# A change to a kernel

A Trainium2 kernel in raw Bass for eight cores. Each change is traced through the code before it is run; then its result is given, and at the end why.

## The inputs

From the reference program:

~~~python
D_MODEL = 1024
BATCH = 8
SEQ = 2048
DEPTH = 2
DEC_BATCH = 128
DEC_SEQ = 8
PAST_LEN = 16384
PAGE_SIZE = 128
LRU_WIDTH = 3 * D_MODEL // 2
LRU_BLOCKS = 8
LRU_BLOCK = LRU_WIDTH // LRU_BLOCKS
LRU_CONV = 4
LRU_C = 8.0
GLA_HEADS = 4
GLA_DK = D_MODEL // (2 * GLA_HEADS)
GLA_DV = D_MODEL // GLA_HEADS
GLA_RANK = 16
GLA_TAU = 16.0
GLA_CHUNK = 64
D_FF = ((8 * D_MODEL // 3 + 127) // 128) * 128
FFN_CONV = 3
NORM_EPS = 1e-6
IN_SIZES = (LRU_WIDTH, LRU_WIDTH, GLA_HEADS * GLA_DK, GLA_HEADS * GLA_DK, GLA_HEADS * GLA_DV,
            GLA_HEADS * GLA_DV, GLA_RANK, D_MODEL, D_MODEL)
N_IN = sum(IN_SIZES)
kernel_name = "hybrid_rglru_gla_convffn_adaln_step"
def setup_inputs(seed: int = 0) -> dict:
    key = jax.random.key(seed)
    ks = iter(jax.random.split(key, 40))
    f32 = jnp.float32
    def nrm(shape, scale=1.0):
        return jax.random.normal(next(ks), shape, f32) * scale
    D = D_MODEL
    a0 = jax.random.uniform(next(ks), (DEPTH, LRU_WIDTH), f32, 0.9, 0.999)
    s = a0 ** (1.0 / LRU_C)
    lam = jnp.log(s) - jnp.log1p(-s)
    return {
        'x_prompt': nrm((BATCH, SEQ, D)),
        'x_sample': nrm((DEC_BATCH, DEC_SEQ, D)),
        'c_prompt': nrm((BATCH, D)),
        'c_sample': nrm((DEC_BATCH, D)),
        'state_lru_h': nrm((DEPTH, DEC_BATCH, LRU_WIDTH)),
        'state_lru_conv': nrm((DEPTH, DEC_BATCH, LRU_CONV - 1, LRU_WIDTH)),
        'state_gla': nrm((DEPTH, DEC_BATCH, GLA_HEADS, GLA_DK, GLA_DV)),
        'state_ffn_conv': nrm((DEPTH, DEC_BATCH, FFN_CONV - 1, D_FF)),
        'ada_w': nrm((DEPTH, D, 6 * D), 0.3 * D ** -0.5),
        'ada_b': nrm((DEPTH, 6 * D), 0.01),
        'norm_mix_g': 1.0 + nrm((DEPTH, D), 0.02),
        'norm_ffn_g': 1.0 + nrm((DEPTH, D), 0.02),
        'w_in': nrm((DEPTH, D, N_IN), D ** -0.5),
        'lru_conv_w': nrm((DEPTH, LRU_CONV, LRU_WIDTH), LRU_CONV ** -0.5),
        'lru_conv_b': nrm((DEPTH, LRU_WIDTH), 0.01),
        'lru_wa': nrm((DEPTH, LRU_BLOCKS, LRU_BLOCK, LRU_BLOCK), LRU_BLOCK ** -0.5),
        'lru_ba': nrm((DEPTH, LRU_WIDTH), 0.01),
        'lru_wx': nrm((DEPTH, LRU_BLOCKS, LRU_BLOCK, LRU_BLOCK), LRU_BLOCK ** -0.5),
        'lru_bx': nrm((DEPTH, LRU_WIDTH), 0.01),
        'lru_lambda': lam,
        'gla_w_lr': nrm((DEPTH, GLA_RANK, GLA_HEADS * GLA_DK), GLA_RANK ** -0.5),
        'gla_b_lr': nrm((DEPTH, GLA_HEADS * GLA_DK), 0.01),
        'gla_norm_g': 1.0 + nrm((DEPTH, GLA_DV), 0.02),
        'w_branch_a': nrm((DEPTH, LRU_WIDTH, D), LRU_WIDTH ** -0.5),
        'w_branch_b': nrm((DEPTH, GLA_HEADS * GLA_DV, D), (GLA_HEADS * GLA_DV) ** -0.5),
        'w_out': nrm((DEPTH, D, D), D ** -0.5),
        'ffn_w_up': nrm((DEPTH, D, 2 * D_FF), D ** -0.5),
        'ffn_conv_w': nrm((DEPTH, FFN_CONV, D_FF), FFN_CONV ** -0.5),
        'ffn_conv_b': nrm((DEPTH, D_FF), 0.01),
        'ffn_w_down': nrm((DEPTH, D_FF, D), D_FF ** -0.5),
        'final_norm_g': 1.0 + nrm((D,), 0.02),
    }
~~~

## The kernel

This version passes the check below. Parts that the changes do not touch are left out, as marked.

~~~python
import numpy as np
from contextlib import ExitStack
import concourse.bass as bass
import concourse.mybir as mybir
from concourse.bass_utils import run_bass_kernel_spmd
F32 = mybir.dt.float32
BF16 = mybir.dt.bfloat16
AF = mybir.ActivationFunctionType
ALU = mybir.AluOpType
MUL, ADD = ALU.mult, ALU.add
NCORES = 8
D = 1024
# ... lines 13 to 18 left out
V_ADAB, V_GMIX, V_GFFN, V_LCW, V_LCB, V_LBA, V_LBX, V_LLAM, V_BLR, V_FCW, V_FCB, V_GFIN, NV = \
    0, 48, 56, 64, 112, 124, 136, 148, 160, 164, 230, 252, 260
GROUPS = [(0, 6, False), (6, 6, False), (12, 4, True)]
# ... lines 22 to 24 left out
BLOCKS = [[(0, 384, 384, 0), (384, 384, 384, 0)],
          [(0, 384, 384, 0), (384, 384, 384, 0)],
          [(0, 256, 256, 0), (256, 384, 256, 128)]]
GN = [768, 768, 640]
# ... lines 29 to 31 left out
    for g3 in range(4):
# ... lines 33 to 41 left out
class Sig:
# ... lines 43 to 47 left out
    def up(self, *key):
        assert key not in self.now, key
        self.n += self.step
        self.now[key] = self.n
        return self.sem, self.step
    def mark(self, *key):
        self.now[key] = self.n
    def at(self, *key):
        if self.book.final:
            return self.sem, self.known[key]
        return self.sem, self.step
class Ring:
    def __init__(self, tiles):
        self.tiles, self.i, self.free, self.place, self.was = tiles, 0, [None] * len(tiles), {}, {}
# ... lines 62 to 67 left out
        self.was[key] = self.free[i]
        self.free[i] = (sig, done)
    def of(self, *key):
        return self.tiles[self.place[key]]
    def before(self, *key):
        was = self.was[key]
        return was and was[0].at(*was[1])
class Banks:
# ... lines 76 to 78 left out
    def take(self, name, key, sig, *done):
        nums = self.RANGES[name]
        i = self.i.get(name, 0)
        self.i[name] = i + 1
        return self.take_bank(nums[i % len(nums)], key, sig, *done)
    def take_bank(self, i, key, sig, *done):
        was, self.free[i] = self.free[i], (sig, done)
        self.place[key] = i
        return self.tiles[i], was and was[0].at(*was[1])
    def of(self, *key):
        return self.tiles[self.place[key]]
# ... lines 90 to 96 left out
def v3(ap2, t):
    return ap2.rearrange("p (j t) -> p j t", t=t)
# ... lines 99 to 106 left out
def program(book):
# ... lines 108 to 140 left out
    with ExitStack() as ctx:
        def sb(name, shape, dt=F32):
            return ctx.enter_context(nc.sbuf_tensor(name, list(shape), dt))
# ... lines 144 to 150 left out
        U = sb("U", (128, 28 * NMAX), BF16)
        yAT = [U[:, 0:12 * n].rearrange("p (c n) -> p c n", n=n) for n in GN]
# ... lines 153 to 179 left out
        vec = [sb("vecs%d" % l, (128, NV)) for l in range(2)]
# ... lines 181 to 203 left out
        wlr = sb("wlr", (16, 512), BF16)
        lhs_t = smpT[:, 0:192].rearrange("p (c s) -> p c s", s=16)
        lcs_t = smpT[:, 192:768].rearrange("p (c s j) -> p c s j", s=16, j=3)
        ONF = ONB[:, :].bitcast(F32)
        fcs_t = ONF[:, 0:704].rearrange("p (c s j) -> p c s j", s=16, j=2)
# ... lines 209 to 215 stand in the diff
        epsc = sb("epsc", (128, 1))
        banks = Banks([ctx.enter_context(nc.psum_tensor("ps%d" % i, [128, 512], F32))[:, :] for i in range(8)])
        konst = sig("konst")
        in_vec, in_c, in_lri, in_wlr = sig("in_vec", 16), sig("in_c", 16), sig("in_lri", 16), sig("in_wlr", 16)
        in_x = [sig("in_x%d" % k, 16) for k in range(8)]
# ... lines 221 to 232 left out
        gla_pe, gla_act, gla_dve, gla_pool = sig("gla_pe"), sig("gla_act"), sig("gla_dve"), sig("gla_pool")
        lru_pe, lru_act, lru_dve, lru_pool = sig("lru_pe"), sig("lru_act"), sig("lru_dve"), sig("lru_pool")
# ... lines 235 to 237 left out
        def smp(g):
            return GROUPS[g][2]
        def ntile(g):
            return GROUPS[g][1] + (1 if smp(g) else 0)
        def unit(u):
            return u // 2, u % 2
# ... lines 244 to 247 left out
        def og_items(g, u):
            if smp(g):
                return [(4 * (u - 2) + cc, b) for cc in range(4) for b in range(2)] if u in (2, 3) else []
            return [(4 * (u % 2) + cc, u // 2 - 1) for cc in range(4)] if 1 < u < 6 else []
# ... lines 252 to 257 left out
        def tiles_at(g, u):
            return TA[g].get(u, [])
        def next_tile(g, u):
            return TA[g].get(u + 1, [])
# ... lines 262 to 278 left out
        kess, atms, ons, kms, qdms = Ring(kes_t), Ring(atm_t), Ring(on_t), Ring(km_t), Ring(qdm_t)
        s0fs = Ring([(s0f_t[i], s0_in[i], s0_out[i]) for i in range(4)])
        s0bs = Ring(s0b_t)
        Ts, Ms, Is, Gs, XCs = Ring(l_t[0:4]), Ring(l_t[4:8]), Ring(l_t[8:12]), Ring(l_t[12:16] + l_t[22:23]), Ring(l_t[16:22])
        xps = Ring([l_t[23][:, 0:192], l_t[23][:, 192:384]])
# ... lines 284 to 409 left out
        def proj(e, out, wv, col0, src, c0, w, kc=8):
# ... lines 411 to 502 left out
        def pe_mods(e, l, hs, name):
            if hs[0] == 0 and l == 0:
                e.wait_ge(*set_act.at("sc"))
            ps, was = banks.take(name, ("mods", l, hs[0]), mod_dve, l, hs[-1])
# ... lines 507 to 590 left out
        def dve_t(e, l, g, which, b, k):
            At = (A1, A2)[which][l]
            c0, w, pw, sw = BLOCKS[g][b]
# ... lines 594 to 602 left out
            if k == 7:
# ... lines 604 to 606 left out
                for k2 in range(8):
# ... lines 608 to 617 left out
                    e.tensor_tensor(out=v3(hT[:, k2, 3 + c0 + pw:3 + c0 + w], 8), in0=t3, in1=bc3(modT[l][:, 24 * which + k2, 1:17], 8),
                                    op=ADD).then_inc(*nrm_dve.up(l, g, which, "hs", k2))
        def act_h(e, l, g, which, b, k):
            c0, w, pw, sw = BLOCKS[g][b]
# ... lines 622 to 633 left out
        def dve_y(e, g, b, k):
# ... lines 635 to 639 left out
            e.scalar_tensor_tensor(out=xs, in0=xs, scalar=vec[1][:, V_GFIN + k:V_GFIN + k + 1], in1=rs[:, :w],
                                   op0=MUL, op1=MUL).then_inc(*nrm_dve.up(1, g, 2, "y", b, k))
# ... lines 642 to 656 left out
        def pe_lr(e, l, g, b):
# ... lines 658 to 661 left out
            ps, was = banks.take("H", ("lr", l, g, b), gla_act, l, g, "lr", b)
# ... lines 663 to 666 left out
        def pe_lg(e, l, g, b, h):
            c0, w = BLOCKS[g][b][0:2]
            ps, was = banks.take("GH"[1 - b], ("lg", l, g, b, h), gla_act, l, g, "e1", b, h)
# ... lines 670 to 675 left out
        def pe_qk(e, l, g, b, h):
            c0, w = BLOCKS[g][b][0:2]
            for name, freed in (("q", "qd"), ("k", "kd")):
# ... lines 679 to 681 left out
                ps, was = banks.take("GH"[1 - b], (name, l, g, b, h), gla_dve, l, g, freed, b, h)
                wait_if(e, was)
                proj(e, ps, slab_k(t, 8, 512), h * 128, hT, 3 + c0, w).then_inc(*gla_pe.up(l, g, name, b, h))
# ... lines 685 to 722 left out
        def dve_cum(e, l, g, b, h):
# ... lines 724 to 728 left out
            e.tensor_tensor_scan(out=gfs.of("cum", l, g, b, h)[:, :w], data0=Rp[:, :w], data1=gfs.of("e1", l, g, b, h)[:, :w], initial=0.0,
                                 op0=MUL, op1=ADD).then_inc(*gla_dve.up(l, g, "cum", b, h))
        def dve_qk(e, l, g, b, h):
            c0, w, pw, sw = BLOCKS[g][b]
            E1, E2 = gfs.of("E1", l, g, b, h), gfs.of("E2", l, g, b, h)
            e.wait_ge(*gla_act.at(l, g, "E2", b, h))
            e.tensor_copy(out=Dt[:, h, c0 // 128:(c0 + pw) // 128], in_=v3(E1[:, :pw], 128)[:, :, 127]).then_inc(*gla_dve.up(l, g, "Dt", b, h))
            if sw:
                e.tensor_copy(out=Ds[:, h, :], in_=v3(E1[:, pw:w], 8)[:, :, 7]).then_inc(*gla_dve.up(l, g, "Ds", h))
            e.wait_ge(*gla_pe.at(l, g, "q", b, h))
            e.scalar_tensor_tensor(out=QD[g][h][:, c0:c0 + w], in0=banks.of("q", l, g, b, h)[:, :w], scalar=float(DK) ** -0.5, in1=E1[:, :w],
                                   op0=MUL, op1=MUL).then_inc(*gla_dve.up(l, g, "qd", b, h))
            K = banks.of("k", l, g, b, h)
# ... lines 742 to 745 left out
            else:
# ... lines 747 to 749 left out
                e.tensor_tensor(out=e3, in0=e3, in1=bc3(Ds[:, h, :], 8), op=MUL).then_inc(*gla_dve.up(l, g, "E3", h))
                e.wait_ge(*gla_dve.at(l, g, "E3", h))
                e.tensor_tensor(out=kee[:, 128 * h:128 * h + 128], in0=K[:, pw:w], in1=E2[:, pw:w], op=MUL).then_inc(*gla_dve.up(l, g, "kd", b, h))
# ... lines 753 to 760 left out
        def pe_v(e, l, g, s, t):
# ... lines 762 to 765 left out
            ps, was = banks.take("HG"[s], ("v", l, g, s, t), gla_act, l, g, "v", s, t)
            wait_if(e, was)
            for k in range(8):
                mm = e.matmul(ps, lhsT=hT[:, k, 3 + t * 128:3 + (t + 1) * 128], rhs=wv[:, k, :], start=k == 0, stop=k == 7)
# ... lines 770 to 773 left out
        def pe_og(e, l, g, items):
            for (c, b) in items:
# ... lines 776 to 779 left out
                ps, was = banks.take("G", ("og", l, g, c, b), gla_act, l, g, "og", c, b)
                wait_if(e, was)
                proj(e, ps, slab_k(t_, 8, 512), c % 4 * 128, hT, 3 + c0, w).then_inc(*gla_pe.up(l, g, "og", c, b))
# ... lines 783 to 788 left out
        def pe_ta(e, l, g, t):
            cs = slice(t * 128, (t + 1) * 128)
            s_tile = t == GROUPS[g][1]
            AT, was = banks.take("G", ("at", l, g, t), gla_dve, l, g, "atm", t)
            wait_if(e, was)
            KT, was = banks.take("G", ("kt", l, g, t), gla_act, l, g, "kes", t)
            wait_if(e, was)
            for h in range(4):
                src = kee[:, 128 * h:128 * h + 128] if s_tile else KD[g][h][:, cs]
# ... lines 798 to 800 left out
            for h in range(4):
                mm = e.matmul(AT[:, 128 * h:128 * h + 128], lhsT=KD[g][h][:, cs], rhs=QD[g][h][:, cs], start=True, stop=True)
            mm.then_inc(*gla_pe.up(l, g, "at", t))
        def act_kes(e, l, g, t):
            wait_if(e, kess.before(l, g, t))
            e.wait_ge(*gla_pe.at(l, g, "kt", t))
            e.copy(out=kess.of(l, g, t), in_=banks.of("kt", l, g, t)[:, 0:256].bitcast(BF16)).then_inc(*gla_act.up(l, g, "kes", t))
        def dve_atm(e, l, g, t):
            wait_if(e, atms.before(l, g, t))
            e.wait_ge(*gla_pe.at(l, g, "at", t))
# ... lines 811 to 827 stand in the diff
                    O, was = banks.take("G", ("o", l, g, t, h // 2), gla_dve, l, g, "on", t, h + 1)
                    wait_if(e, was)
                osl = O[:, (h % 2) * 256:(h % 2) * 256 + 256]
                e.matmul(osl, lhsT=atm[:, 128 * h:128 * h + 128], rhs=vTM[g][:, t, h * 256:(h + 1) * 256], start=True, stop=False)
                if t > 0:
                    e.wait_ge(*gla_pool.at(l, g, "Sb", t - 1, h))
# ... lines 834 to 842 stand in the diff
                    e.wait_ge(*gla_pool.at(l, g, "Sb", t - 1, h))
                elif g > 0:
# ... lines 845 to 851 stand in the diff
        def pool_Sb(e, l, g, t):
            for h in range(4):
                e.wait_ge(*gla_pe.at(l, g, "o", t, h))
                e.wait_ge(*gla_dve.at(l, g, "S", t, h))
                e.tensor_scalar(out=Sbf[l][:, h, :], in0=S32[l][:, h, :], scalar1=Dt[:, h, t:t + 1], scalar2=None, op0=MUL).then_inc(*gla_pool.up(l, g, "Sb", t, h))
        def act_osq(e, l, g, t):
            po = 12 * (t % 2)
            s_tile = t == GROUPS[g][1]
            if t >= 2:
                e.wait_ge(*gla_dve.at(l, g, "on", t - 2, 3))
# ... lines 862 to 880 left out
        def dve_on(e, l, g, t):
            po = 12 * (t % 2)
            on = ons.of(l, g, t)
            wait_if(e, ons.before(l, g, t))
            e.wait_ge(*gla_act.at(l, g, "ors", t))
            for h in range(4):
                if t == GROUPS[g][1]:
                    O = os_t[h]
                else:
                    O = banks.of("o", l, g, t, h // 2)[:, (h % 2) * 256:(h % 2) * 256 + 256]
                e.scalar_tensor_tensor(out=on[:, h * 256:(h + 1) * 256], in0=O, scalar=ssq[:, po + 8 + h:po + 9 + h], in1=gn[l][:], op0=MUL, op1=MUL).then_inc(*gla_dve.up(l, g, "on", t, h))
        def pe_tn(e, l, g, t):
            on = ons.of(l, g, t)
            done = ("yt", l, g, t), gla_dve, l, g, "yB", t
            yps, was = banks.take("G", *done)
            wait_if(e, was)
            ypv = yps.bitcast(BF16).rearrange("p (c t) -> p c t", t=128)
            e.wait_ge(*gla_dve.at(l, g, "on", t, 3))
# ... lines 899 to 901 left out
        def dve_yB(e, l, g, t):
# ... lines 903 to 906 left out
            e.tensor_tensor(out=yb, in0=ypv, in1=yb, op=MUL).then_inc(*gla_dve.up(l, g, "yB", t))
# ... lines 908 to 922 left out
        def pool_sample(e, l, g, h, steps):
            t = GROUPS[g][1]
            kes = kess.of(l, g, t)
            if h == 0 and 0 in steps:
                e.wait_ge(*gla_act.at(l, g, "kes", t))
            if 0 in steps:
                wait_if(e, kms.before(l, h))
                e.tensor_tensor(out=v3(kms.of(l, h), 128), in0=bcm(kes[:, 128 * h:128 * h + 128], 4), in1=bc3(M4[:], 128),
                                op=MUL).then_inc(*gla_pool.up(l, g, "km", h))
# ... lines 932 to 936 left out
        def pe_sample(e, l, g, h, steps):
            t = GROUPS[g][1]
            atm, km, qdm = atms.of(l, g, t), v3(kms.of(l, h), 128), qdms.of(l, h)
            if 0 in steps:
                if h == 0:
                    e.wait_ge(*gla_dve.at(l, g, "atm", t))
# ... lines 943 to 949 left out
            for q in steps:
# ... lines 951 to 956 left out
                KV, was = banks.take("L", ("kvS", l, h, q), gla_dve, l, g, "Ss", h, q)
# ... lines 958 to 973 left out
        def dve_sample(e, l, g, h, steps):
            for q in steps:
                sf, land, _ = s0fs.of(l, h, q)
                KV = banks.of("kvS", l, h, q)
# ... lines 978 to 984 left out
        def pe_xl(e, l, g, u):
            g3, b = unit(u)
# ... lines 987 to 990 left out
            for ci in range(3):
                ps, was = banks.take("X", ("xl", l, g, u, ci), lru_dve, l, g, "conv", u, ci)
                wait_if(e, was)
                proj(e, ps, tiled_view(t, 0, ci, 8), 0, hT, c0, w + 3).then_inc(*lru_pe.up(l, g, "xl", u, ci))
        def pe_gates(e, l, g, u):
            g3, b = unit(u)
            w = BLOCKS[g][b][1]
            ta, _ = slab("xl%d" % g3, l, g)
            tx, _ = slab("gl%d" % g3, l, g)
            wa = ta[:, 3072:3968].rearrange("p (k n) -> p k n", n=128)
            wx = tx[:, 3072:3968].rearrange("p (k n) -> p k n", n=128)
            e.wait_ge(*lru_pool.at(l, g, "xcb", u, 2))
            for ci in range(3):
                c = 3 * g3 + ci
                prs = [(pi - 7 * g3, k - 3 * g3) for pi, (k, m) in enumerate(LRU_PAIRS) if m == c]
                for name, wv, freed in (("r", wa, "tr"), ("i", wx, "ti")):
                    ps, was = banks.take("L", (name, l, g, u, ci), lru_act, l, g, freed, u, ci)
                    wait_if(e, was)
                    for ii, (pi, k) in enumerate(prs):
                        mm = e.matmul(ps[:, :w], lhsT=wv[:, pi, :], rhs=xbs.of("xcb", l, g, u, k)[:, :w], start=ii == 0, stop=ii == len(prs) - 1)
                    mm.then_inc(*lru_pe.up(l, g, name, u, ci))
        def pe_gl(e, l, g, u, chunks):
            g3, b = unit(u)
            c0, w = BLOCKS[g][b][0:2]
            t, landed_ = slab("gl%d" % g3, l, g)
            if b == 0 and 0 in chunks:
                e.wait_ge(*landed_)
            for ci in chunks:
                ps, was = banks.take("L", ("gl", l, g, u, ci), lru_act, l, g, "ge", u, ci)
                wait_if(e, was)
                proj(e, ps, tiled_view(t, 0, ci, 8), 0, hT, 3 + c0, w).then_inc(*lru_pe.up(l, g, "gl", u, ci))
        def act_xs(e, l, g, u):
            g3, b = unit(u)
            c0, w, pw, sw = BLOCKS[g][b]
            if not sw:
                return
            for ci in range(3):
                c = 3 * g3 + ci
                xp3 = xps.of(l, g, u, ci)[:, 0:176].rearrange("p (j t) -> p j t", t=11)
                wait_if(e, xps.before(l, g, u, ci))
                if u == 1 and ci == 0:
                    e.wait_ge(*in_lc.at("lc", l))
                e.copy(out=xp3[:, :, 0:3], in_=lcs_t[:, c, :, :]).then_inc(*lru_act.up(l, g, "halo", u, ci))
                e.wait_ge(*lru_pe.at(l, g, "xl", u, ci))
# ... lines 1035 to 1068 stand in the diff
                wait_if(e, xbs.before("xcb", l, g, u, ci))
                e.wait_ge(*lru_dve.at(l, g, "tap", u, ci, 2))
                e.tensor_copy(out=xbs.of("xcb", l, g, u, ci)[:, :w], in_=XCs.of(l, g, u, ci)[:, :w]).then_inc(*lru_pool.up(l, g, "xcb", u, ci))
        def act_gelu(e, l, g, u, chunks):
            w = BLOCKS[g][u % 2][1]
            if u == 0 and 0 in chunks:
# ... lines 1075 to 1078 left out
            for ci in chunks:
                wait_if(e, Gs.before(l, g, u, ci))
                e.wait_ge(*lru_pe.at(l, g, "gl", u, ci))
                e.activation(out=Gs.of(l, g, u, ci)[:, :w], in_=banks.of("gl", l, g, u, ci)[:, :w],
                             func=AF.Gelu_apprx_tanh).then_inc(*lru_act.up(l, g, "ge", u, ci))
        def act_tanh(e, l, g, u):
            g3, b = unit(u)
            w = BLOCKS[g][b][1]
            dr = der[l]
            for ci in range(3):
                c = 3 * g3 + ci
                for name, done, ring, col in (("r", "tr", Ts, 28), ("i", "ti", Is, 40)):
# ... lines 1091 to 1094 left out
        def act_exps(e, l, g, u, after=None):
            g3, b = unit(u)
# ... lines 1097 to 1099 left out
            for ci in range(3):
                c = 3 * g3 + ci
                T, M = Ts.of(l, g, u, ci), Ms.of(l, g, u, ci)
                wait_if(e, Ms.before(l, g, u, ci))
                e.activation(out=M[:, :w], in_=T[:, :w], func=AF.Exp, scale=dr[:, 12 + c:13 + c], bias=dr[:, 12 + c:13 + c]).then_inc(*lru_act.up(l, g, "em", u, ci))
                e.wait_ge(*lru_act.at(l, g, "em", u, ci))
                e.activation(out=T[:, :w], in_=T[:, :w], func=AF.Exp, scale=dr[:, c:c + 1], bias=dr[:, c:c + 1]).then_inc(*lru_act.up(l, g, "ea", u, ci))
                if after:
                    after(ci)
        def act_sqrt(e, l, g, u):
            w = BLOCKS[g][u % 2][1]
# ... lines 1111 to 1155 stand in the diff
                pe_ss(e, *prev, 1, 7, 4)
            pe_lr(e, l, g, 0)
            pe_xl(e, l, g, 0)
            pe_heads(e, l, g, 0)
            pe_lr(e, l, g, 1)
            pe_xl(e, l, g, 1)
            for u in range(8):
                pe_gl(e, l, g, u, range(1 if og_items(g, u - 1)[3:] and not smp(g) else 0, 3))
# ... lines 1164 to 1170 stand in the diff
                if 0 < u < 7:
                    pe_xl(e, l, g, u + 1)
                for t in next_tile(g, u):
                    pe_ta(e, l, g, t)
                if u == 0:
# ... lines 1176 to 1178 left out
                elif u == 1:
                    for t in range(ntile(g)):
                        pe_v(e, l, g, 1, t)
                pe_og(e, l, g, og_items(g, u)[:3])
                if mods_br(l, g, u):
# ... lines 1184 to 1189 stand in the diff
                if smp(g) and u == 3:
                    pe_ta(e, l, g, GROUPS[g][1])
                for h in heads_s(g, u):
                    pe_sample(e, l, g, h, range(4))
        def act_branches(e, l, g):
# ... lines 1195 to 1208 left out
            for u in range(8):
                if heads_s(g, u - 1):
# ... lines 1211 to 1213 left out
                    for t in tiles_at(g, u):
                        act_osq(e, l, g, t)
                else:
                    act_gelu(e, l, g, u, [0, 1])
                    for t in tiles_at(g, u):
                        act_osq(e, l, g, t)
                    act_gelu(e, l, g, u, [2])
                act_tanh(e, l, g, u)
                for t in tiles_at(g, u):
                    act_ors(e, l, g, t)
# ... lines 1224 to 1239 stand in the diff
                act_og(e, l, g, og_items(g, u))
                for m in GATES[g].get(u, []):
                    act_G(e, l, g, m)
                if smp(g) and u == 3:
                    act_kes(e, l, g, GROUPS[g][1])
            if smp(g):
                act_osq(e, l, g, GROUPS[g][1])
                act_ors(e, l, g, GROUPS[g][1])
        def dve_branches(e, l, g):
            if l == 1:
                for k in range(8):
                    dve_t(e, 1, g, 0, 1, k)
            elif g > 0:
                for k in range(8):
# ... lines 1254 to 1282 stand in the diff
                    dve_atm(e, l, g, GROUPS[g][1])
                for h in heads_s(g, u):
                    dve_sample(e, l, g, h, range(4))
            if smp(g):
                dve_on(e, l, g, GROUPS[g][1])
            for t in TN[g][8]:
                dve_yB(e, l, g, t)
        def pool_branches(e, l, g):
            def put(name):
                src, n = {"v": (dwqv, 4096), "og": (dwqv, 4096), "xl": (dwxl, 3968), "gl": (dwgl, 3968), "ab": (dwab, 2560)}[name[:-1]]
# ... lines 1293 to 1306 left out
            for u in range(1, 8):
                for h in heads_s(g, u - 1):
                    pool_sample(e, l, g, h, range(4, 8))
                for t in tiles_at(g, u):
# ... lines 1311 to 1346 left out
        def sp_branches_out(e, l, g):
            if smp(g):
                e.wait_ge(*lru_dve.at(l, g, "lho", 7, 2))
                e.wait_ge(*lru_act.at(l, g, "lc", 7, 2))
                e.dma_start(out=olhs[l], in_=lhs_t).then_inc(*out_lc.up("h", l))
                e.dma_start(out=olcs[l], in_=lcs_t).then_inc(*out_lc.up("c", l))
                e.wait_ge(*lru_dve.at(l, g, "yA", 7, 2))
# ... lines 1354 to 1358 left out
        def pe_G(e, l, g, m, name="all"):
# ... lines 1360 to 1366 left out
            for b in range(2):
                c0, w = BLOCKS[g][b][0:2]
                for i, x in enumerate("AB"):
                    ps, was = banks.take(name, ("g" + x, l, g, m, b), mrg_act, l, g, x, m, b)
                    wait_if(e, was)
                    proj(e, ps, tiled_view(t, off + 1024 * i, 0, 8), 0, hT, 3 + c0, w).then_inc(*mrg_pe.up(l, g, "g" + x, m, b))
# ... lines 1373 to 1380 left out
        def pe_merge(e, l, g):
# ... lines 1382 to 1385 left out
            for (m, b) in merge_order():
# ... lines 1387 to 1393 left out
                for k in range(12):
                    if m == 0 and k in (0, 9):
                        e.wait_ge(*lru_dve.at(l, g, "yA", (4 if k == 0 else 6) + b, 2))
# ... lines 1397 to 1405 left out
        def act_merge(e, l, g):
            if smp(g):
                for q in range(4, 8):
                    e.wait_ge(*s0fs.of(l, 3, q)[2].at(l, 3, q))
                e.wait_ge(*gla_dve.at(l, g, "on", GROUPS[g][1], 3))
            for m in range(0 if smp(g) else 2, 8):
                act_G(e, l, g, m)
        def dve_merge(e, l, g):
            for (m, b) in merge_order():
                c0, w = BLOCKS[g][b][0:2]
                for x in "AB":
# ... lines 1417 to 1419 left out
                    e.scalar_tensor_tensor(out=gt[:, :w], in0=gt[:, :w], scalar=1.0, in1=banks.of(x, l, g, m, b)[:, :w],
                                           op0=ADD, op1=MUL).then_inc(*mrg_dve.up(l, g, x, m, b))
                e.wait_ge(*mrg_dve.at(l, g, "B", m, b))
                e.tensor_tensor(out=mrgT[g][:, m, c0:c0 + w], in0=gfs.of("gA", l, g, m, b)[:, :w], in1=gfs.of("gB", l, g, m, b)[:, :w],
                                op=ADD).then_inc(*mrg_dve.up(l, g, "add", m, b))
        def pool_merge(e, l, g):
            e.wait_ge(*gla_pe.at(l, g, "oS", 3, 7) if smp(g) else gla_pe.at(l, g, "o", GROUPS[g][1] - 1, 3))
# ... lines 1427 to 1439 left out
        def dve_resid(e, l, g, name, mo, b, gate_off):
            c0, w, pw, sw = BLOCKS[g][b]
            ps = banks.of(name, l, g, mo, b)
# ... lines 1443 to 1447 left out
            if sw:
# ... lines 1449 to 1452 left out
                e.tensor_tensor(out=v3(tmp, 8), in0=v3(ps[:, pw:w], 8), in1=bc3(modT[l][:, gate_off + mo, 1:17], 8), op=MUL).then_inc(*prj_dve.up(l, g, name, "s", mo))
# ... lines 1454 to 1456 left out
        def pe_out(e, l, g):
# ... lines 1458 to 1460 left out
            for b in range(2):
                c0, w = BLOCKS[g][b][0:2]
                for mo in range(8):
                    ps, was = banks.take("out", ("out", l, g, mo, b), prj_dve, l, g, "out", mo, b)
# ... lines 1465 to 1540 left out
        def act_up(e, l, g):
            items = up_items()
            for i in range(len(items) + 1):
                if i < len(items):
                    f, b = items[i]
                    c0, w, pw, sw = BLOCKS[g][b]
                    ps = banks.of("ug", l, g, f, b)
# ... lines 1548 to 1552 left out
                    if sw:
                        xp3 = xps.of("fx", l, g, f)[:, 0:160].rearrange("p (j t) -> p j t", t=10)
# ... lines 1555 to 1567 left out
        def dve_up(e, l, g):
            items = up_items()
            cw = vec[l][:, V_FCW:V_FCW + 66]
            for i in range(len(items) + 2):
                if i < len(items):
                    f, b = items[i]
                    c0, w, pw, sw = BLOCKS[g][b]
                    ps = banks.of("ug", l, g, f, b)
                    cv = gfs.of("cv", l, g, f, b)
                    e.wait_ge(*ffn_act.at(l, g, "xs", f) if sw else ffn_act.at(l, g, "tap", f, b))
                    for j in (1, 0):
                        wj = cw[:, j * 22 + f:j * 22 + f + 1]
# ... lines 1580 to 1582 left out
                        if sw:
                            op.then_inc(*ffn_dve.up(l, g, "tapp", j, f))
                            xp3 = xps.of("fx", l, g, f)[:, 0:160].rearrange("p (j t) -> p j t", t=10)
# ... lines 1586 to 1614 left out
        def pe_dn(e, l, g):
            nn = next_norm(l, g)
            after = dn_sums()
            for (mo, b) in dn_order():
# ... lines 1619 to 1622 left out
                ps, was = banks.take("dn", ("dn", l, g, mo, b), prj_dve, l, g, "dn", mo, b)
# ... lines 1624 to 1835 left out
def kernel(x_prompt, x_sample, c_prompt, c_sample, state_lru_h, state_lru_conv, state_gla, state_ffn_conv,
# ... lines 1837 to 1843 left out
    vec = np.zeros((2, 128, NV), f32)
# ... lines 1845 to 1868 left out
    def retile(wm):
        wm = np.asarray(wm, f32)
        L, K, M = wm.shape
# ... lines 1872 to 1883 left out
    up = retile(ffn_w_up).reshape(2, 22, 2, 128, 1024).transpose(0, 1, 3, 2, 4)
# ... lines 1885 to 1908 left out
        for g, (t0, nt, smp) in enumerate(GROUPS):
# ... lines 1910 to 1936 left out
        for g, (t0, nt, smp) in enumerate(GROUPS):
# ... lines 1938 to 1950 left out
~~~

## The check

Each version is built for the chip and then run in the instruction-level simulator with its race detector on. The run must end, and the outputs must be finite and agree with the reference within bounds. A version can fail by a data race, a semaphore race, a deadlock, NaN or inf, wrong values, a read of memory that it has not written, or a refusal by the build. The simulator fills memory that was never written with NaN and refuses most reads of bytes that still belong to an earlier tile.

## Change 1, to the kernel above

~~~diff
--- before.py
+++ after.py
@@ -209,7 +209,7 @@
         fco_t = ONF[:, 704:1408].rearrange("p (c s j) -> p c s j", s=16, j=2)
         Dt = sb("Dt", (128, 4, 6))
         Ds = sb("Ds", (128, 4, 16))
-        hz = sb("hz", (128, 16))
+        hz = sb("hz", (128, 3, 16))
         ssq = sb("ssq", (128, 24))
         junk = sb("junk", (128, 256), BF16)
         warm = sb("warm", (128, 64))
@@ -811,17 +811,19 @@
             m = maskS if t == GROUPS[g][1] else maskP
             e.tensor_tensor(out=v3(atms.of(l, g, t)[:, :], 128), in0=v3(banks.of("at", l, g, t), 128), in1=bcm(m[:], 4),
                             op=MUL).then_inc(*gla_dve.up(l, g, "atm", t))
-        def pe_tb(e, l, g, t):
-            cs = slice(t * 128, (t + 1) * 128)
-            kes, atm = kess.of(l, g, t), atms.of(l, g, t)
+        def pe_kv(e, l, g, t):
+            kes = kess.of(l, g, t)
             e.wait_ge(*gla_act.at(l, g, "kes", t))
             e.wait_ge(*gla_act.at(l, g, "v", 1, ntile(g) - 1))
             for h in range(4):
                 if h % 2 == 0:
-                    KV, was = banks.take("G", ("kv", l, g, t, h // 2), gla_dve, l, g, "S", t, h + 1)
+                    KV, was = banks.take("X", ("kv", l, g, t, h // 2), gla_dve, l, g, "S", t, h + 1)
                     wait_if(e, was)
                 e.matmul(KV[:, (h % 2) * 256:(h % 2) * 256 + 256], lhsT=kes[:, 128 * h:128 * h + 128], rhs=vTM[g][:, t, h * 256:(h + 1) * 256],
                          start=True, stop=True).then_inc(*gla_pe.up(l, g, "kv", t, h))
+        def pe_o(e, l, g, t):
+            cs = slice(t * 128, (t + 1) * 128)
+            atm = atms.of(l, g, t)
             e.wait_ge(*gla_dve.at(l, g, "atm", t))
             for h in range(4):
                 if h % 2 == 0:
@@ -834,9 +836,9 @@
                 elif g > 0:
                     e.wait_ge(*gla_pool.at(l, g - 1, "Sb", GROUPS[g - 1][1] - 1, h))
                 e.matmul(osl, lhsT=QD[g][h][:, cs], rhs=Sbf[l][:, h, :], start=False, stop=True).then_inc(*gla_pe.up(l, g, "o", t, h))
-        def dve_S(e, l, g, t):
+        def dve_S(e, l, g, t, heads):
             S = S32[l]
-            for h in range(4):
+            for h in heads:
                 KV = banks.of("kv", l, g, t, h // 2)[:, (h % 2) * 256:(h % 2) * 256 + 256]
                 scal = Dt[:, h, t - 1:t] if t > 0 else 1.0
                 if t > 0:
@@ -845,7 +847,7 @@
                     e.wait_ge(*gla_dve.at(l, g - 1, "Sn", h))
                 e.wait_ge(*gla_pe.at(l, g, "kv", t, h | 1))
                 e.scalar_tensor_tensor(out=S[:, h, :], in0=S[:, h, :], scalar=scal, in1=KV, op0=MUL, op1=ADD).then_inc(*gla_dve.up(l, g, "S", t, h))
-            if t == GROUPS[g][1] - 1:
+            if t == GROUPS[g][1] - 1 and 3 in heads:
                 for h in range(4):
                     e.wait_ge(*gla_pool.at(l, g, "Sb", t, h))
                     e.tensor_scalar(out=S[:, h, :], in0=S[:, h, :], scalar1=Dt[:, h, t:t + 1], scalar2=None, op0=MUL).then_inc(*gla_dve.up(l, g, "Sn", h))
@@ -1035,34 +1037,45 @@
                 e.copy(out=xp3[:, :, 3:11], in_=v3(banks.of("xl", l, g, u, ci)[:, 3 + pw:3 + w], 8)).then_inc(*lru_act.up(l, g, "xs", u, ci))
                 e.wait_ge(*lru_act.at(l, g, "xs", u, ci))
                 e.copy(out=lcs_t[:, c, :, :], in_=xp3[:, :, 8:11]).then_inc(*lru_act.up(l, g, "lc", u, ci))
-        def dve_conv(e, l, g, u, chunks=range(3)):
+        def dve_conv(e, l, g, u, ci, j):
             g3, b = unit(u)
             c0, w, pw, sw = BLOCKS[g][b]
-            cw = vec[l][:, V_LCW:V_LCW + 48]
-            for ci in chunks:
-                c = 3 * g3 + ci
-                ps = banks.of("xl", l, g, u, ci)
-                xc = XCs.of(l, g, u, ci)
+            c = 3 * g3 + ci
+            ps, xc = banks.of("xl", l, g, u, ci), XCs.of(l, g, u, ci)
+            wj = vec[l][:, V_LCW + j * 12 + c:V_LCW + j * 12 + c + 1]
+            if j == 3:
                 wait_if(e, XCs.before(l, g, u, ci))
                 if (l, u) == (0, 0) and ci == 0:
                     e.wait_ge(*nrm_dve.at(l, g, 0, "free", 1))
                 e.wait_ge(*(lru_act.at(l, g, "xs", u, ci) if sw else lru_pe.at(l, g, "xl", u, ci)))
-                e.tensor_scalar(out=xc[:, :w], in0=ps[:, 3:3 + w], scalar1=cw[:, 36 + c:37 + c], scalar2=vec[l][:, V_LCB + c:V_LCB + c + 1],
+                e.tensor_scalar(out=xc[:, :w], in0=ps[:, 3:3 + w], scalar1=wj, scalar2=vec[l][:, V_LCB + c:V_LCB + c + 1],
                                 op0=MUL, op1=ADD).then_inc(*lru_dve.up(l, g, "tap", u, ci, 3))
-                for j in range(3):
-                    wj = cw[:, j * 12 + c:j * 12 + c + 1]
-                    e.wait_ge(*lru_dve.at(l, g, "tap", u, ci, j - 1 if j else 3))
-                    op = e.scalar_tensor_tensor(out=xc[:, :pw], in0=ps[:, j:j + pw], scalar=wj, in1=xc[:, :pw], op0=MUL, op1=ADD)
-                    if sw:
-                        xp3 = xps.of(l, g, u, ci)[:, 0:176].rearrange("p (j t) -> p j t", t=11)
-                        xs3 = v3(xc[:, pw:w], 8)
-                        op = e.scalar_tensor_tensor(out=xs3, in0=xp3[:, :, j:j + 8], scalar=wj, in1=xs3, op0=MUL, op1=ADD)
-                    op.then_inc(*lru_dve.up(l, g, "tap", u, ci, j))
+                return
+            e.wait_ge(*lru_dve.at(l, g, "tap", u, ci, j - 1 if j else 3))
+            op = e.scalar_tensor_tensor(out=xc[:, :pw], in0=ps[:, j:j + pw], scalar=wj, in1=xc[:, :pw], op0=MUL, op1=ADD)
+            if sw:
+                xp3 = xps.of(l, g, u, ci)[:, 0:176].rearrange("p (j t) -> p j t", t=11)
+                xs3 = v3(xc[:, pw:w], 8)
+                op = e.scalar_tensor_tensor(out=xs3, in0=xp3[:, :, j:j + 8], scalar=wj, in1=xs3, op0=MUL, op1=ADD)
+            op.then_inc(*lru_dve.up(l, g, "tap", u, ci, j))
+            if j == 2:
                 if sw:
                     if l == 1 and u == 1 and ci == 0:
                         e.wait_ge(*out_p.at("lc", 0))
                     e.tensor_copy(out=LHo[:, c, :], in_=ps[:, pw:pw + 3]).then_inc(*lru_dve.up(l, g, "LHo", u, ci))
                 lru_dve.mark(l, g, "conv", u, ci)
+        def dve_conv_woven(e, l, g, u, on=(), atm=()):
+            two = BLOCKS[g][u % 2][3] > 0
+            for ci, j in ((0, 3), (1, 3), (0, 0), (1, 0) if two else (2, 3)):
+                dve_conv(e, l, g, u, ci, j)
+            for t in on:
+                dve_on(e, l, g, t)
+            for ci, j in ((0, 1), (1, 1), (0, 2), (1, 2)) if two else ((0, 1), (1, 0), (0, 2), (2, 0), (1, 1), (2, 1)):
+                dve_conv(e, l, g, u, ci, j)
+            for t in atm:
+                dve_atm(e, l, g, t)
+            for ci, j in ((2, 3), (2, 0), (2, 1), (2, 2)) if two else ((1, 2), (2, 2)):
+                dve_conv(e, l, g, u, ci, j)
         def pool_xcb(e, l, g, u):
             w = BLOCKS[g][u % 2][1]
             for ci in range(3):
@@ -1111,45 +1124,68 @@
             for ci in range(3):
                 M = Ms.of(l, g, u, ci)
                 e.activation(out=M[:, :w], in_=M[:, :w], func=AF.Sqrt, scale=-1.0, bias=1.0).then_inc(*lru_act.up(l, g, "sq", u, ci))
-        def dve_scan(e, l, g, u, ci):
+        def dve_m1(e, l, g, u, ci):
             g3, b = unit(u)
             c0, w, pw, sw = BLOCKS[g][b]
-            c = 3 * g3 + ci
-            T, M, I_, G, xc = [r.of(l, g, u, ci) for r in (Ts, Ms, Is, Gs, XCs)]
+            T, M, I_ = Ts.of(l, g, u, ci), Ms.of(l, g, u, ci), Is.of(l, g, u, ci)
             e.wait_ge(*lru_act.at(l, g, "sq", u, ci))
             if g == 0 and b == 0:
                 e.memset(M[:, 0:1], 1.0).then_inc(*lru_dve.up(l, g, "one", u, ci))
                 e.wait_ge(*lru_dve.at(l, g, "one", u, ci))
             e.scalar_tensor_tensor(out=M[:, :w], in0=I_[:, :w], scalar=1.0, in1=M[:, :w], op0=ADD, op1=MUL).then_inc(*lru_dve.up(l, g, "m1", u, ci))
-            e.wait_ge(*lru_dve.at(l, g, "m1", u, ci))
-            e.scalar_tensor_tensor(out=M[:, :w], in0=M[:, :w], scalar=0.5, in1=xc[:, :w], op0=MUL, op1=MUL).then_inc(*lru_dve.up(l, g, "m2", u, ci))
-            e.wait_ge(*lru_pool.at(l, g, "xcb", u, ci))
             if sw:
-                a3, b3 = v3(T[:, pw:w], 8), v3(M[:, pw:w], 8)
                 if u == 1 and ci == 0:
                     e.wait_ge(*in_lc.at("lc", l))
-                if (u, ci) != (1, 0):
-                    pu, pc = (u, ci - 1) if ci else (u - 2, 2)
-                    e.wait_ge(*lru_dve.at(l, g, "h1", pu, pc))
-                e.tensor_tensor(out=hz[:], in0=a3[:, :, 0], in1=lhs_t[:, c, :], op=MUL).then_inc(*lru_dve.up(l, g, "h0", u, ci))
+                if u > 1:
+                    e.wait_ge(*lru_dve.at(l, g, "h1", u - 2, ci))
+                e.tensor_tensor(out=hz[:, ci, :], in0=v3(T[:, pw:w], 8)[:, :, 0], in1=lhs_t[:, 3 * g3 + ci, :],
+                                op=MUL).then_inc(*lru_dve.up(l, g, "h0", u, ci))
+        def dve_m2(e, l, g, u, ci):
+            w, pw, sw = BLOCKS[g][u % 2][1:4]
+            T, M = Ts.of(l, g, u, ci), Ms.of(l, g, u, ci)
+            e.wait_ge(*lru_dve.at(l, g, "m1", u, ci))
+            e.scalar_tensor_tensor(out=M[:, :w], in0=M[:, :w], scalar=0.5, in1=XCs.of(l, g, u, ci)[:, :w], op0=MUL,
+                                   op1=MUL).then_inc(*lru_dve.up(l, g, "m2", u, ci))
+            if sw:
                 e.wait_ge(*lru_dve.at(l, g, "h0", u, ci))
-                e.tensor_tensor(out=b3[:, :, 0], in0=b3[:, :, 0], in1=hz[:], op=ADD).then_inc(*lru_dve.up(l, g, "h1", u, ci))
-                e.memset(a3[:, :, 0:1], 0.0).then_inc(*lru_dve.up(l, g, "a0", u, ci))
-                e.wait_ge(*lru_dve.at(l, g, "a0", u, ci))
-                e.tensor_tensor_scan(out=xc[:, pw:w], data0=T[:, pw:w], data1=M[:, pw:w], initial=0.0, op0=MUL, op1=ADD).then_inc(*lru_dve.up(l, g, "scans", u, ci))
+                e.memset(v3(T[:, pw:w], 8)[:, :, 0:1], 0.0).then_inc(*lru_dve.up(l, g, "a0", u, ci))
+        def dve_scan(e, l, g, u, ci):
+            g3, b = unit(u)
+            c0, w, pw, sw = BLOCKS[g][b]
+            c = 3 * g3 + ci
+            T, M, xc = Ts.of(l, g, u, ci), Ms.of(l, g, u, ci), XCs.of(l, g, u, ci)
+            e.wait_ge(*lru_pool.at(l, g, "xcb", u, ci))
             e.wait_ge(*lru_dve.at(l, g, "m2", u, ci))
+            if sw:
+                b3 = v3(M[:, pw:w], 8)
+                e.tensor_tensor(out=b3[:, :, 0], in0=b3[:, :, 0], in1=hz[:, ci, :], op=ADD).then_inc(*lru_dve.up(l, g, "h1", u, ci))
             if b > 0:
                 e.wait_ge(*lru_dve.at(l, g, "hs", u - 1, ci))
             elif g > 0:
                 e.wait_ge(*lru_dve.at(l, g - 1, "hs", u + 1, ci))
             e.tensor_tensor_scan(out=xc[:, :pw], data0=T[:, :pw], data1=M[:, :pw], initial=HS[l][:, c:c + 1],
-                                 op0=MUL, op1=ADD).then_inc(*lru_dve.up(l, g, "scan", u, ci))
+                                 op0=MUL, op1=ADD).then_inc(*lru_dve.up(l, g, "scanp", u, ci))
+            if sw:
+                e.wait_ge(*lru_dve.at(l, g, "h1", u, ci))
+                e.tensor_tensor_scan(out=xc[:, pw:w], data0=T[:, pw:w], data1=M[:, pw:w], initial=0.0, op0=MUL,
+                                     op1=ADD).then_inc(*lru_dve.up(l, g, "scans", u, ci))
+            lru_dve.mark(l, g, "scan", u, ci)
+        def dve_hs(e, l, g, u, ci):
+            g3, b = unit(u)
+            c0, w, pw, sw = BLOCKS[g][b]
+            c = 3 * g3 + ci
+            xc = XCs.of(l, g, u, ci)
             e.wait_ge(*lru_dve.at(l, g, "scan", u, ci))
             e.tensor_copy(out=HS[l][:, c:c + 1], in_=xc[:, pw - 1:pw]).then_inc(*lru_dve.up(l, g, "hs", u, ci))
             if sw:
                 e.tensor_copy(out=lhs_t[:, c, :], in_=v3(xc[:, pw:w], 8)[:, :, 7]).then_inc(*lru_dve.up(l, g, "lho", u, ci))
+        def dve_yA(e, l, g, u, ci):
+            g3, b = unit(u)
+            c0, w = BLOCKS[g][b][0:2]
+            e.wait_ge(*lru_dve.at(l, g, "scan", u, ci))
             e.wait_ge(*lru_act.at(l, g, "ge", u, ci))
-            e.tensor_tensor(out=yAT[g][:, c, c0:c0 + w], in0=xc[:, :w], in1=G[:, :w], op=MUL).then_inc(*lru_dve.up(l, g, "yA", u, ci))
+            e.tensor_tensor(out=yAT[g][:, 3 * g3 + ci, c0:c0 + w], in0=XCs.of(l, g, u, ci)[:, :w], in1=Gs.of(l, g, u, ci)[:, :w],
+                            op=MUL).then_inc(*lru_dve.up(l, g, "yA", u, ci))
         def pe_branches(e, l, g):
             prev = (1, g, 0) if l == 1 else (1, g - 1, 2) if g > 0 else None
             if prev:
@@ -1164,7 +1200,9 @@
                 for h in heads_s(g, u - 1):
                     pe_sample(e, l, g, h, range(4, 8))
                 for t in tiles_at(g, u):
-                    pe_tb(e, l, g, t)
+                    if not og_items(g, u - 1)[3:] or smp(g):
+                        pe_kv(e, l, g, t)
+                    pe_o(e, l, g, t)
                 for t in TN[g].get(u, []):
                     pe_tn(e, l, g, t)
                 pe_gates(e, l, g, u)
@@ -1184,6 +1222,8 @@
                     pe_mods(e, l, [h for h, _ in mods_br(l, g, u)], "L")
                 if og_items(g, u) and not smp(g):
                     pe_gl(e, l, g, u + 1, [0])
+                    for t in next_tile(g, u):
+                        pe_kv(e, l, g, t)
                 pe_og(e, l, g, og_items(g, u)[3:])
                 for m in GATES[g].get(u, []):
                     pe_G(e, l, g, m, "G")
@@ -1224,16 +1264,19 @@
                 act_exps(e, l, g, u, (lambda ci: act_v(e, l, g, 0, 2 + ci)) if u == 0 else None)
                 if 0 < u < 7:
                     act_xs(e, l, g, u + 1)
-                for t in next_tile(g, u):
-                    act_kes(e, l, g, t)
                 if u == 0:
                     for t in range(5, ntile(g)):
                         act_v(e, l, g, 0, t)
                     act_heads(e, l, g, 1)
                 elif u == 1:
+                    for t in next_tile(g, u):
+                        act_kes(e, l, g, t)
                     for t in range(3):
                         act_v(e, l, g, 1, t)
                 act_sqrt(e, l, g, u)
+                if u > 1:
+                    for t in next_tile(g, u):
+                        act_kes(e, l, g, t)
                 if u == 1:
                     for t in range(3, ntile(g)):
                         act_v(e, l, g, 1, t)
@@ -1254,29 +1297,43 @@
                     dve_y(e, g - 1, 1, k)
             def conv_0(h):
                 if h < 3:
-                    dve_conv(e, l, g, 0, [h])
+                    for j in (3, 0, 1, 2):
+                        dve_conv(e, l, g, 0, h, j)
             dve_heads(e, l, g, 0, conv_0)
-            dve_conv(e, l, g, 1)
+            dve_conv_woven(e, l, g, 1)
             dve_heads(e, l, g, 1)
             for u in range(1, 9):
+                dve_m1(e, l, g, u - 1, 0)
+                dve_m1(e, l, g, u - 1, 1)
+                dve_m2(e, l, g, u - 1, 0)
+                dve_m1(e, l, g, u - 1, 2)
+                dve_m2(e, l, g, u - 1, 1)
                 dve_scan(e, l, g, u - 1, 0)
+                dve_m2(e, l, g, u - 1, 2)
+                dve_hs(e, l, g, u - 1, 0)
+                dve_scan(e, l, g, u - 1, 1)
+                dve_yA(e, l, g, u - 1, 0)
                 for h in heads_s(g, u - 1):
                     dve_sample(e, l, g, h, range(4, 8))
                 for t in tiles_at(g, u):
-                    dve_S(e, l, g, t)
-                dve_scan(e, l, g, u - 1, 1)
+                    dve_S(e, l, g, t, range(2))
+                dve_hs(e, l, g, u - 1, 1)
+                dve_scan(e, l, g, u - 1, 2)
+                dve_yA(e, l, g, u - 1, 1)
+                for t in tiles_at(g, u):
+                    dve_S(e, l, g, t, range(2, 4))
                 if u < 8:
                     for t in TN[g].get(u, []):
                         dve_yB(e, l, g, t)
-                dve_scan(e, l, g, u - 1, 2)
-                for t in tiles_at(g, u):
-                    dve_on(e, l, g, t)
-                for t in next_tile(g, u):
-                    dve_atm(e, l, g, t)
+                dve_hs(e, l, g, u - 1, 2)
+                dve_yA(e, l, g, u - 1, 2)
+                if u < 7:
+                    dve_conv_woven(e, l, g, u + 1, tiles_at(g, u), next_tile(g, u))
+                else:
+                    for t in tiles_at(g, u):
+                        dve_on(e, l, g, t)
                 for h in heads_s(g, u):
                     dve_qdm(e, l, g, h)
-                if u < 7:
-                    dve_conv(e, l, g, u + 1)
                 for h, _ in mods_br(l, g, u):
                     dve_mod(e, l, h)
                 if smp(g) and u == 3:
~~~

### Trace

1. The hunks, in order.
 - `hz` grows from (128,16) to (128,3,16) fp32, 128 more bytes per partition.
 - `pe_tb` splits into `pe_kv` (KV now from bank range "X", not "G") and `pe_o`.
 - `dve_S` takes a head list; the final `Sn` block runs only with head 3.
 - `dve_conv` becomes one tap per call; `dve_conv_woven` interleaves chunks with `dve_on` and `dve_atm`.
 - `dve_scan` splits into `dve_m1`, `dve_m2`, `dve_scan`, `dve_hs`, `dve_yA`; keys "scanp" and a marked "scan" appear.
 - PE issues some `pe_kv` one unit early; ACT moves `act_kes` behind `act_sqrt` for u > 1; the DVE loop is reordered.

2. Which tiles get which calls? PE issues early KV when `og_items(g, u) and not smp(g)`. For prompt groups this is u = 2..5, four items each, so `[3:]` holds one. The start-of-unit guard `not og_items(g, u - 1)[3:] or smp(g)` is true for u = 2 and 7, false for 3..6. A tile at u = 2 or 7 gets KV at unit start, tiles at 3..6 one unit early. Each gets exactly one, and the sample group always uses the start. No duplicate `up` key arises.

3. Are any calls lost? `act_kes` no longer runs for u = 0, and `dve_atm` for `next_tile(g, 7)` is gone. The old DVE loop began at u = 1, so a tile at unit 1 never had an "atm" though PE would wait for one; the table therefore has no unit 1. PE's loop ends at u = 7, so a tile at unit 8 had no KV for `dve_S`. Both dropped cases are empty.

4. Is V loaded before an early KV? `pe_kv` keeps `e.wait_ge(*gla_act.at(l, g, "v", 1, ntile(g) - 1))`. The first KV is the unit 2 tile, so PE has passed it before every `pe_o`. The kes wait precedes each KV; the atm wait stays in `pe_o`.

5. Does KV in X overwrite projections still being read? `take` returns the last occupant of the physical bank whatever the range name. An xl bank is released by "conv", marked after tap 2 and, with samples, after LHo. ACT's read of that bank is covered because tap 3 waits on "xs". KV banks are released by "S" of head 1 or 3, and `dve_S` waits for `kv` of `h | 1`, so DVE never reads a bank while its second matmul writes. The PSUM collision that the Trainium skill describes under "PSUM — Partial Sum Buffer" is kept out by these semaphores.

6. Can X deadlock? RANGES is left out. Take three banks. PE unit 3: `pe_xl(4)` fills b0,b1,b2; KV for unit 4 takes two released by conv(4,0), conv(4,1). DVE reaches these in its iteration 3, needing xl(4), the on/atm inputs already issued by `pe_o` and `pe_ta`, and nothing later from PE. PE unit 4: `pe_xl(5)` waits for conv(4,2), S(t,1) and S(t,3). DVE iteration 4 does both S halves before conv(5). No cycle. With only two banks, tap (2,3) would precede the end of chunk 0 and hang; the printed lines do not fix the count.

7. Can G deadlock, since `dve_on` now follows the first taps of conv(u+1)? PE order in a unit is o0, o1, yt, gates, xl(u+1), at, kt. An at bank waiting on "on" of this tile is safe: xl(u+1) was issued first. Only a yt whose bank held o0 of the same unit would close a cycle, which needs two G banks or two tiles in one TN entry. Those lines are left out, so no fault follows.

8. Does ACT cycle? For u > 1, PE's early KV waits on kes, behind exps, xs(u+1) and sqrt(u). These need gates(u) and xl(u+1), both issued before KV. `Ms` has four tiles, so (u,2) reuses (u-1,1), whose scan in DVE iteration u now precedes S. `Gs` has five: (u,2) reuses (u-1,0), whose `yA` also precedes S. For u = 1 kes still precedes the V copies, which share G.

9. Sample halo: `xps` has two tiles, so xs(u+1,2) needs chunk 0 finished. With `two` true the order is (0,3),(1,3),(0,0),(1,0), on, (0,1),(1,1),(0,2),(1,2), atm, then chunk 2. Chunk 2 starts only after the release; `dve_on` needs "ors", which ACT issues before xs. The three lists give every (ci,j) pair once: 4+4+4 with `two`, 4+6+2 without. Per chunk the order is 3,0,1,2.

10. Tap columns: `V_LCW + j * 12 + c` gives 36 + c at j = 3, the old slice. The previous tap's wait precedes each read-modify-write. "VectorE: DVE Perf Modes" in the Trainium skill says the DRAIN does not make same-engine read-after-write safe, so each wait matters here; all are present.

11. Scan pieces: `dve_m2` waits m1. `dve_scan` waits m2 and xcb before overwriting xc. For samples, h0 writes `hz[:, ci, :]` after h1 of u-2; `a0` waits h0 before clearing T. h1 follows a0 in the counted semaphore, so the wait on "h1" before the sample scan covers a0 as well, and also M's new first column. The prompt scan uses disjoint columns `[:, :pw]`. HS is read after "hs" of the previous unit; "hs" and "yA" wait on the mark, which equals the "scans" count, or "scanp" without samples.

12. Does an early m1 read a wrong state? h0 reads `lhs_t[:, 3 * g3 + ci]`; it is rewritten only by `lho` of that same chunk, after its scan. Unit 1 of each layer waits for `in_lc`. Releases hold too: `hs` and `lho` of a chunk precede its `yA`, so an XC tile freed by yA has no reader left.

13. S halves: `Sn` needs Sb(t,0..3), which needs o(t) and S(t,0..3). All four S are issued before it, and PE's `pe_o` precedes any later wait on that tile's Sn. The order closes.

14. Weighing: no certain fault appears. The riskiest new access is KV written into an X bank that convolution taps read; `banks.take("X", ...)` with `wait_if(e, was)` on "conv" closes it. The residual risk is a hang through the unseen bank ranges. The forecast is a pass.

Verdict before the run: it passes the check (chance of passing: 81 in 100).

### Result

The version passed the check. It also gave the right result on a Trainium2 chip.

## Why change 1 passed

A near version deadlocked:

~~~text
DeadlockException: Deadlock detected!
simulate(): machine quiescent with 5 timeline(s) still parked — deadlock:
  Core 0: PE waits for ACT, ACT waits for PE.
  Core 0: PE is stuck at I-670 (EventSemaphore, just before kernel.py:769): gla_act (Sem156) is 42 and must be >= 44. ACT I-21882 (TensorCopy, kernel.py:773) would add 1, but comes 1 instruction after I-21881, where ACT is stuck; 571 more instructions would add to it.
  Core 0: ACT is stuck at I-21881 (EventSemaphore, just before kernel.py:773): gla_pe (Sem155) is 36 and must be >= 37. PE I-678 (Matmult, kernel.py:769) would add 1, but comes 8 instructions after I-670, where PE is stuck; 777 more instructions would add to it.
[cut]
~~~

From that version to this one (the hunks that bear on the fault; 2 others are left out):

~~~diff
--- before.py
+++ after.py
@@ -1269,9 +1270,12 @@
                     act_heads(e, l, g, 1)
                 elif u == 1:
+                    for t in next_tile(g, u):
+                        act_kes(e, l, g, t)
                     for t in range(3):
                         act_v(e, l, g, 1, t)
                 act_sqrt(e, l, g, u)
-                for t in next_tile(g, u):
-                    act_kes(e, l, g, t)
+                if u > 1:
+                    for t in next_tile(g, u):
+                        act_kes(e, l, g, t)
                 if u == 1:
                     for t in range(3, ntile(g)):
~~~

At u = 1 PE issues `pe_ta(e, l, g, t)`, whose `banks.take("G", ("kt", l, g, t), gla_act, l, g, "kes", t)` holds a G bank until kes. It then issues `pe_v(e, l, g, 1, t)`, which takes G banks too. ACT must therefore issue `act_kes` before the copy of the V tile that takes the kt bank. The passing version does so under `elif u == 1:`; the kernel before change 1 did so as well.

The near version placed the copies of V tiles 0 to 2 and `act_sqrt` before `act_kes`. Its message fits. PE stops before a V matmul until gla_act is 44, while the value is 42. ACT stops before the copy that makes 43, because gla_pe is 36 and must be 37. That increment comes from I-678, the eighth matmul after PE's wait at I-670.

The likely counts are V copies 0, 1, 2 at 41, 42, 43 and kes at 44. V tile 2 then wants the kt bank. With one tile at unit 2 this implies three G banks: at, kt, v0, v1 on the at bank, v2 on the kt bank.

The rule comes from the code and the message: a copy that frees a bank must not queue behind a copy whose producer waits for that bank.

The trace in hindsight. Step 8 decided it: "For u = 1 kes still precedes the V copies, which share G" is the order the near version lost. It did not count the G banks.

Step 12 is false in "rewritten only by `lho`": each layer's load behind `in_lc.at("lc", l)` also writes `lhs_t`. The step's own wait on `in_lc` covers it.

Steps 6 and 7 rested on left-out ranges and TN entries. The pass settles that this X range does not hang, and the message points to three G banks. Step 8's `Ms` and `Gs` releases and step 9's `xps` release are also left out; the pass shows no hang there. The other counts hold, among them 128 bytes, 4+4+4 and 4+6+2.

To carry over. When an evacuation copy is moved on ACT, list the later PE writes that rotate onto its PSUM bank, and check that no ACT copy waiting for one of those writes now stands ahead of it.
